# Rescheduling the projection-phase prologue: input load order, filter-network pacing, and moving the row-scale broadcast into the Hyena/attention phase

A Trainium2 kernel in Tile, reviewed for correctness before it was run.

## The reference

~~~python
import math
import jax, jax.numpy as jnp
from jax import lax
import numpy as np
D_MODEL = 2048
BATCH = 1
SEQ = 256
DEPTH = 1
HYENA_WIDTH = 1024
CONV_WIDTH = 3
FILTER_EMB_DIM = 33
FILTER_HIDDEN = 64
DECAY_TARGET = 1e-2
FAST_DECAY_PCT = 0.3
SLOW_DECAY_PCT = 1.5
DECAY_SHIFT = 0.05
N_HEADS = 8
QK_NOPE_DIM = 128
QK_ROPE_DIM = 64
V_HEAD_DIM = 128
Q_LORA_RANK = 512
KV_LORA_RANK = 256
ROPE_THETA = 10000.0
Q_BLOCK = 128
ATTN_WIDTH = N_HEADS * V_HEAD_DIM
MIX_WIDTH = HYENA_WIDTH + ATTN_WIDTH
IN_PROJ_WIDTH = 3 * HYENA_WIDTH + Q_LORA_RANK + KV_LORA_RANK + QK_ROPE_DIM
D_FF = 5632
NORM_EPS = 1e-6
kernel_name = "hybrid_hyena_mla_convffn_sandwich"
def _rmsnorm(x, gain):
    xf = x.astype(jnp.float32)
    y = xf * lax.rsqrt(jnp.mean(xf * xf, axis=-1, keepdims=True) + NORM_EPS)
    return (y * gain.astype(jnp.float32)).astype(x.dtype)
def _dwconv_centred(x, w, b):
    k = w.shape[0]
    half = k // 2
    s = x.shape[1]
    xp = jnp.pad(x, ((0, 0), (half, half), (0, 0)))
    return sum(xp[:, j:j + s] * w[j] for j in range(k)) + b
def _position_features(L):
    t = jnp.linspace(0.0, 1.0, L, dtype=jnp.float32)[:, None]
    bands = (FILTER_EMB_DIM - 1) // 2
    w = 2.0 * math.pi * jnp.arange(L, dtype=jnp.float32) / L
    f = jnp.linspace(1e-4, bands - 1, bands, dtype=jnp.float32)
    ang = w[:, None] * f[None, :]
    return t, jnp.concatenate([t, jnp.cos(ang), -jnp.sin(ang)], axis=-1)
def _implicit_filters(t, z, w1, b1, fr1, w2, b2, fr2, w3):
    f32 = jnp.float32
    L = t.shape[0]
    h = jnp.sin(fr1.astype(f32) * (z @ w1.astype(f32) + b1.astype(f32)))
    h = jnp.sin(fr2.astype(f32) * (h @ w2.astype(f32) + b2.astype(f32)))
    h = h @ w3.astype(f32)
    max_decay = math.log(DECAY_TARGET) / FAST_DECAY_PCT
    min_decay = math.log(DECAY_TARGET) / SLOW_DECAY_PCT
    deltas = jnp.abs(jnp.linspace(min_decay, max_decay, HYENA_WIDTH, dtype=f32))
    window = jnp.exp(-t * deltas[None, :]) + DECAY_SHIFT
    h = h.reshape(L, 2, HYENA_WIDTH) * window[:, None, :]
    h_fwd, h_bwd = h[:, 0], h[:, 1]
    return jnp.concatenate([h_fwd, jnp.zeros((1, HYENA_WIDTH), f32), h_bwd[1:][::-1]], axis=0)
def _bidir_long_conv(u, k2, bias):
    L = u.shape[1]
    n = 2 * L
    uf = jnp.fft.rfft(u.astype(jnp.float32), n=n, axis=1)
    kf = jnp.fft.rfft(k2, n=n, axis=0)
    y = jnp.fft.irfft(uf * kf[None], n=n, axis=1)[:, :L]
    return (y + u.astype(jnp.float32) * bias.astype(jnp.float32)).astype(u.dtype)
def _rope(x, cos, sin):
    x1, x2 = jnp.split(x, 2, axis=-1)
    return x * cos + jnp.concatenate([-x2, x1], axis=-1) * sin
def _mla(c_q, c_kv, k_pe, q_norm_gain, w_uq, kv_norm_gain, w_ukv, cos, sin):
    B, S, _ = c_q.shape
    dqk = QK_NOPE_DIM + QK_ROPE_DIM
    q = (_rmsnorm(c_q, q_norm_gain) @ w_uq).reshape(B, S, N_HEADS, dqk)
    q_nope, q_pe = q[..., :QK_NOPE_DIM], q[..., QK_NOPE_DIM:]
    kv = (_rmsnorm(c_kv, kv_norm_gain) @ w_ukv).reshape(B, S, N_HEADS, QK_NOPE_DIM + V_HEAD_DIM)
    k_nope, v = kv[..., :QK_NOPE_DIM], kv[..., QK_NOPE_DIM:]
    q_pe = _rope(q_pe, cos[:, None, :], sin[:, None, :])
    k_pe = _rope(k_pe, cos, sin)
    q = jnp.concatenate([q_nope, q_pe], axis=-1)
    k = jnp.concatenate([k_nope, jnp.broadcast_to(k_pe[:, :, None, :], (B, S, N_HEADS, QK_ROPE_DIM))], axis=-1)
    scale = dqk ** -0.5
    nb = S // Q_BLOCK
    qb = q.reshape(B, nb, Q_BLOCK, N_HEADS, dqk).transpose(1, 0, 2, 3, 4)
    def attend(q_blk):
        s = jnp.einsum('bqhd,bkhd->bhqk', q_blk, k).astype(jnp.float32) * scale
        p = jax.nn.softmax(s, axis=-1).astype(v.dtype)
        return jnp.einsum('bhqk,bkhd->bqhd', p, v)
    o = lax.map(attend, qb)
    return o.transpose(1, 0, 2, 3, 4).reshape(B, S, ATTN_WIDTH)
def setup_inputs(seed: int = 0) -> dict:
    key = jax.random.key(seed)
    ks = jax.random.split(key, 32)
    f32 = jnp.float32
    def nrm(k, shape, scale):
        return jax.random.normal(k, shape, f32) * scale
    def gain(k, n):
        return 1.0 + 0.05 * jax.random.normal(k, (DEPTH, n), f32)
    return {
        "x": nrm(ks[0], (BATCH, SEQ, D_MODEL), 1.0),
        "pre_mix_gain": gain(ks[1], D_MODEL),
        "w_in": nrm(ks[2], (DEPTH, D_MODEL, IN_PROJ_WIDTH), D_MODEL ** -0.5),
        "hyena_conv_w": nrm(ks[3], (DEPTH, CONV_WIDTH, 3 * HYENA_WIDTH), CONV_WIDTH ** -0.5),
        "hyena_conv_b": nrm(ks[4], (DEPTH, 3 * HYENA_WIDTH), 0.02),
        "filt_w1": nrm(ks[5], (DEPTH, FILTER_EMB_DIM, FILTER_HIDDEN), FILTER_EMB_DIM ** -0.5),
        "filt_b1": nrm(ks[6], (DEPTH, FILTER_HIDDEN), 0.02),
        "filt_freq1": 1.0 + 0.1 * jax.random.normal(ks[7], (DEPTH, FILTER_HIDDEN), f32),
        "filt_w2": nrm(ks[8], (DEPTH, FILTER_HIDDEN, FILTER_HIDDEN), FILTER_HIDDEN ** -0.5),
        "filt_b2": nrm(ks[9], (DEPTH, FILTER_HIDDEN), 0.02),
        "filt_freq2": 1.0 + 0.1 * jax.random.normal(ks[10], (DEPTH, FILTER_HIDDEN), f32),
        "filt_w3": nrm(ks[11], (DEPTH, FILTER_HIDDEN, 2 * HYENA_WIDTH), FILTER_HIDDEN ** -0.5),
        "hyena_bias": nrm(ks[12], (DEPTH, HYENA_WIDTH), 0.5),
        "q_norm_gain": gain(ks[13], Q_LORA_RANK),
        "w_uq": nrm(ks[14], (DEPTH, Q_LORA_RANK, N_HEADS * (QK_NOPE_DIM + QK_ROPE_DIM)), Q_LORA_RANK ** -0.5),
        "kv_norm_gain": gain(ks[15], KV_LORA_RANK),
        "w_ukv": nrm(ks[16], (DEPTH, KV_LORA_RANK, N_HEADS * (QK_NOPE_DIM + V_HEAD_DIM)), KV_LORA_RANK ** -0.5),
        "hyena_out_gain": gain(ks[17], HYENA_WIDTH),
        "attn_out_gain": gain(ks[18], ATTN_WIDTH),
        "w_out": nrm(ks[19], (DEPTH, MIX_WIDTH, D_MODEL), MIX_WIDTH ** -0.5),
        "post_mix_gain": gain(ks[20], D_MODEL),
        "pre_ffn_gain": gain(ks[21], D_MODEL),
        "w_up": nrm(ks[22], (DEPTH, D_MODEL, 2 * D_FF), D_MODEL ** -0.5),
        "ffn_conv_w": nrm(ks[23], (DEPTH, CONV_WIDTH, D_FF), CONV_WIDTH ** -0.5),
        "ffn_conv_b": nrm(ks[24], (DEPTH, D_FF), 0.02),
        "w_down": nrm(ks[25], (DEPTH, D_FF, D_MODEL), D_FF ** -0.5),
        "post_ffn_gain": gain(ks[26], D_MODEL),
    }
def reference(x, pre_mix_gain, w_in, hyena_conv_w, hyena_conv_b, filt_w1, filt_b1, filt_freq1,
              filt_w2, filt_b2, filt_freq2, filt_w3, hyena_bias, q_norm_gain, w_uq, kv_norm_gain,
              w_ukv, hyena_out_gain, attn_out_gain, w_out, post_mix_gain, pre_ffn_gain, w_up,
              ffn_conv_w, ffn_conv_b, w_down, post_ffn_gain):
    B, S, _ = x.shape
    pos = jnp.arange(S, dtype=jnp.float32)
    inv_freq = 1.0 / (ROPE_THETA ** (jnp.arange(0, QK_ROPE_DIM, 2, dtype=jnp.float32) / QK_ROPE_DIM))
    ang = pos[:, None] * inv_freq[None, :]
    ang = jnp.concatenate([ang, ang], axis=-1)
    cos = jnp.cos(ang).astype(x.dtype)
    sin = jnp.sin(ang).astype(x.dtype)
    t, z = _position_features(S)
    h = x
    for l in range(DEPTH):
        xn = _rmsnorm(h, pre_mix_gain[l])
        proj = xn @ w_in[l]
        o1 = 3 * HYENA_WIDTH
        o2 = o1 + Q_LORA_RANK
        o3 = o2 + KV_LORA_RANK
        xh, c_q, c_kv, k_pe = proj[..., :o1], proj[..., o1:o2], proj[..., o2:o3], proj[..., o3:]
        xh = _dwconv_centred(xh, hyena_conv_w[l], hyena_conv_b[l])
        x0 = xh[..., :HYENA_WIDTH]
        x1 = xh[..., HYENA_WIDTH:2 * HYENA_WIDTH]
        v = xh[..., 2 * HYENA_WIDTH:]
        k2 = _implicit_filters(t, z, filt_w1[l], filt_b1[l], filt_freq1[l], filt_w2[l], filt_b2[l],
                               filt_freq2[l], filt_w3[l])
        y_hyena = x0 * _bidir_long_conv(x1 * v, k2, hyena_bias[l])
        y_attn = _mla(c_q, c_kv, k_pe, q_norm_gain[l], w_uq[l], kv_norm_gain[l], w_ukv[l], cos, sin)
        mixed = jnp.concatenate([_rmsnorm(y_hyena, hyena_out_gain[l]),
                                 _rmsnorm(y_attn, attn_out_gain[l])], axis=-1) @ w_out[l]
        h = h + _rmsnorm(mixed, post_mix_gain[l])
        hn = _rmsnorm(h, pre_ffn_gain[l])
        gu = hn @ w_up[l]
        g = _dwconv_centred(gu[..., :D_FF], ffn_conv_w[l], ffn_conv_b[l])
        u = gu[..., D_FF:]
        f = (jax.nn.gelu(g, approximate=True) * u) @ w_down[l]
        h = h + _rmsnorm(f, post_ffn_gain[l])
    return h
_drawn_inputs = setup_inputs
def setup_inputs(seed=0):
    import zlib
    import numpy as np
    out = dict(_drawn_inputs(seed))
    spreads = {}
    factors = {'hyena_conv_b': 2.808, 'filt_b1': 3.223, 'ffn_conv_b': 5.011}
    for name, (base, spread) in spreads.items():
        noise = np.random.default_rng([zlib.crc32(name.encode()), seed]).standard_normal(out[name].shape)
        drawn = base * np.exp(spread * noise) if base else spread * noise
        out[name] = __import__('jax').numpy.asarray(drawn.astype(out[name].dtype))
    for name, factor in factors.items():
        out[name] = (out[name] * factor).astype(out[name].dtype)
    return out
~~~

## The kernel before

This version passed the check below.

Parts that the change does not touch are left out, as marked.

~~~python
import math
from contextlib import ExitStack
import numpy as np
import concourse.bacc as bacc
import concourse.bass as bass
import concourse.tile as tile
from concourse import mybir
from concourse.bass_utils import run_bass_kernel_spmd
from concourse.masks import make_identity
F32 = mybir.dt.float32
F32R = mybir.dt.float32r
AF = mybir.ActivationFunctionType
ALU = mybir.AluOpType
AX = mybir.AxisListType
P = 128
D = 2048
S = 256
KD = D // P
HW = 1024
NH = 8
RQ = 512
RKV = 256
ROPE = 64
DFF = 5632
NF = DFF // P
EPS = 1e-6
EMB = 33
FH = 64
SCALE = (128 + ROPE) ** -0.5
MAGIC = 12582912.0
# ... lines 31 to 33 left out
PI_LO = 3.1415925
V_PREMIX = 0
V_HCW = 16
V_HCB = 88
V_HBIAS = 112
V_QG = 120
V_KVG = 124
V_HG = 126
V_AG = 134
V_FCW = 142
V_FCB = 274
V_ALL = 318
def _body(ctx, tc, a):
# ... lines 47 to 49 left out
    const = ctx.enter_context(tc.tile_pool(name="const", bufs=1))
    wp = ctx.enter_context(tc.tile_pool(name="wp", bufs=4))
    psA = ctx.enter_context(tc.tile_pool(name="psA", bufs=2, space=bass.MemoryType.PSUM))
    psB = ctx.enter_context(tc.tile_pool(name="psB", bufs=3, space=bass.MemoryType.PSUM))
    psC = ctx.enter_context(tc.tile_pool(name="psC", bufs=3, space=bass.MemoryType.PSUM))
    def acc(name):
        return psA.tile([P, 512], F32, tag="acc", name=name)
    def mi(name):
        return psB.tile([P, 512], F32, tag="mi", name=name)
    def mj(name):
        return psC.tile([P, 512], F32, tag="mj", name=name)
    vec = const.tile([P, V_ALL], F32, name="vec")
    ident = const.tile([P, P], F32, name="ident")
    ones = const.tile([P, P], F32, name="ones")
    neghalf = const.tile([P, 1], F32, name="neghalf")
    def vc(i):
        return vec[:, i : i + 1]
    def split(dst, src):
        nc.scalar.copy(dst[0], src)
        nc.vector.tensor_sub(dst[1], src, dst[0].bitcast(F32))
    def split_scaled(hi, lo, src, g):
        ins = box["act"] = nc.scalar.activation(hi, src, AF.Copy, scale=g)
        box["dve"] = nc.vector.scalar_tensor_tensor(lo, src, g, hi.bitcast(F32), op0=ALU.mult, op1=ALU.subtract)
        return ins
    def mm3(ps, lh, ll, rh, rl, first, last):
        ins = nc.tensor.matmul(ps, lhsT=lh, rhs=rh, start=first, stop=False)
        nc.tensor.matmul(ps, lhsT=lh, rhs=rl, start=False, stop=False)
        nc.tensor.matmul(ps, lhsT=ll, rhs=rh, start=False, stop=last)
        return ins
    def wmm(ps, wh, wl, xt, first, last):
        nc.tensor.matmul(ps, lhsT=wh, rhs=xt, start=first, stop=False)
        nc.tensor.matmul(ps[:, :, 0, :], lhsT=wl, rhs=xt[:, :, 0, :], start=False, stop=last)
    def wm3(ps, wh, wl, xt, first, last):
        nc.tensor.matmul(ps, lhsT=wh, rhs=xt[:, :, 0, :], start=first, stop=False)
        nc.tensor.matmul(ps, lhsT=wh, rhs=xt[:, :, 1, :], start=False, stop=False)
        nc.tensor.matmul(ps, lhsT=wl, rhs=xt[:, :, 0, :], start=False, stop=last)
    def as4(ps):
        return ps.rearrange("p (b j t) -> p b j t", b=2, j=2)
    def join(dst, ps4, pool, tag, name, eng):
        d = dst.rearrange("p (b t) -> p b t", b=2)
        if eng is nc.vector:
            lo = pool.tile([P, 2, P], F32, tag=tag, name=name, bufs=2)
            nc.scalar.copy(lo, ps4[:, :, 1, :])
            nc.vector.tensor_add(d, ps4[:, :, 0, :], lo)
        else:
            both = pool.tile([P, 2, 2, P], F32, tag=tag, name=name, bufs=1)
            nc.scalar.copy(both, ps4)
            nc.gpsimd.tensor_tensor(d, both[:, :, 0, :], both[:, :, 1, :], op=ALU.add)
    def load(src, n, name):
        raw = wp.tile([P, 1024], F32, tag="raw", name=name)
        nc.sync.dma_start(raw[:, :n], src)
        return raw
    def split_w(raw, n, name, pool=None, cut=None):
        pool = pool or wp
        h = pool.tile([P, 1024], F32R, tag="wh", name=name + "h")
        l = pool.tile([P, 1024], F32R, tag="wl", name=name + "l")
        box["cast"] = nc.scalar.copy(h[:, :n], raw[:, :n])
        for e, o in ((nc.vector, slice(0, cut or n)), (nc.gpsimd, slice(cut or n, n))):
            if o.start < n:
                box["lo"] = e.tensor_tensor(l[:, o], raw[:, o], h[:, o].bitcast(F32), op=ALU.subtract)
        return h, l
    def stage(src, n, name, pool=None, cut=None):
        return split_w(load(src, n, name), n, name, pool, cut)
    def rms_scale(ss, n, name, pool, bufs=4):
        v = pool.tile([P, 1], F32, tag="rv", name=name + "v", bufs=bufs)
        nc.vector.tensor_scalar(v, ss, 1.0 / n, EPS, op0=ALU.mult, op1=ALU.add)
        r = pool.tile([P, 1], F32, tag="rr", name=name + "r", bufs=bufs)
        nc.gpsimd.tensor_tensor(r, v, neghalf, op=ALU.pow)
        return r
    def bcast_rows(ps, r, b, pool, nm):
        dg = pool.tile([P, P], F32, tag="dg", name=f"dg{nm}{b}", bufs=2)
        nc.vector.tensor_scalar(dg, ident, r, None, op0=ALU.mult)
        nc.tensor.matmul(ps[:, b * P : (b + 1) * P], lhsT=ones, rhs=dg, start=True, stop=True)
    chains = []
    box = {}
    def pause(n):
        for _ in range(n):
            yield
    def turn():
        for c in list(chains):
            if next(c, False) is False:
                chains.remove(c)
    make_identity(nc, ident)
    l_stack = es()
    yp = l_stack.enter_context(tc.tile_pool(name="yp", bufs=1, side="left"))
    spec = l_stack.enter_context(tc.tile_pool(name="spec", bufs=1, side="left"))
    xTp = l_stack.enter_context(tc.tile_pool(name="xTp", bufs=1, side="left"))
    xT = [xTp.tile([P, 2, 2, P], F32R, name=f"xT{k}") for k in range(KD)]
    ya = [yp.tile([P, S], F32, name=f"ya{i}") for i in range(8)]
    yh = [yp.tile([P, S], F32, name=f"yh{i}") for i in range(8)]
    sqa = yp.tile([P, S], F32, name="sqa")
    sqh = yp.tile([P, S], F32, name="sqh")
    rbx = yp.tile([P, S], F32, name="rbx")
    rope = yp.tile([P, 2, 2, ROPE], F32, name="rope")
    tabk = spec.tile([P, 2, 2, P], F32, name="tabk")
    tabf = [spec.tile([P, 2, 2, P], F32R, name=f"tabf{i}") for i in range(2)]
    tabi = spec.tile([P, 2, 2, P], F32, name="tabi")
    h2 = spec.tile([P, S], F32R, name="h2")
    pre_stack = es()
    pre = pre_stack.enter_context(tc.tile_pool(name="pre", bufs=1, side="right"))
    x = a["x"]
    zT = pre.tile([EMB, S], F32, name="zT")
    fv = pre.tile([P, 4], F32, name="fv")
    fw1 = pre.tile([EMB, P], F32, name="fw1")
    fw2 = pre.tile([FH, P], F32, name="fw2")
    nc.vector.memset(ones, 1.0)
    nc.vector.memset(neghalf, -0.5)
    sqx = pre.tile([P, S], F32, name="sqx")
    xraw = pre.tile([P, KD, 2, P], F32, name="xraw")
    def load_xT(k0, k1):
        nc.sync.dma_start(xraw[:, k0:k1].rearrange("p k b t -> p k (b t)"), a["xT"][:, k0:k1])
    def split_x(k):
# ... lines 162 to 164 left out
    pk = [acc("pk0"), mi("pk1")]
    rx = []
    def square_x(k):
        src = xraw[:, k].rearrange("p b t -> p (b t)")
        if k == 0:
            nc.scalar.activation(sqx, src, AF.Square)
        else:
            t = pre.tile([P, S], F32, tag="sqt", name=f"sqx{k}", bufs=2)
            with tc.issue_after(box["cast"].ins):
                nc.scalar.activation(t, src, AF.Square)
            nc.gpsimd.tensor_tensor(sqx, sqx, t, op=ALU.add)
    def row_scales():
        for k in range(KD):
            square_x(k)
            if k > 2:
                yield
        ps = mj("ssx")
        for b in range(2):
            nc.tensor.matmul(ps[:, b : b + 1], lhsT=sqx[:, b * P : (b + 1) * P], rhs=ones[:, 0:1],
                             start=True, stop=True)
        for b in range(2):
            rx.append(rms_scale(ps[:, b : b + 1], D, f"rx{b}", yp))
        yield
        prb = mj("prb")
        for b in range(2):
            bcast_rows(prb, rx[b], b, pre, "x")
        nc.scalar.copy(rbx, prb[:, :S])
    def sin_layer(ps, i, name, h):
        arg = pre.tile([P, S], F32, tag="sarg", name=name + "a")
        nc.vector.tensor_scalar(arg, ps, fv[:, 2 * i : 2 * i + 1], fv[:, 2 * i + 1 : 2 * i + 2],
                                op0=ALU.add, op1=ALU.mult)
        kk = pre.tile([P, S], F32, tag="skk", name=name + "k")
        nc.vector.tensor_scalar(kk, arg, 1.0 / (2 * math.pi), MAGIC, op0=ALU.mult, op1=ALU.add)
        nc.vector.tensor_scalar(kk, kk, -MAGIC, None, op0=ALU.add)
        for c in (C1, C2, C3):
            nc.vector.scalar_tensor_tensor(arg, kk, -c, arg, op0=ALU.mult, op1=ALU.add)
        nc.vector.tensor_scalar(arg, arg, PI_LO, -PI_LO, op0=ALU.min, op1=ALU.max)
        nc.scalar.activation(h, arg, AF.Sin)
    def filter_net():
        yield
        for t, nm in ((zT, "zT"), (fw1, "filt_w1"), (fv, "fvec"), (fw2, "filt_w2")):
            nc.sync.dma_start(t, a[nm])
        yield from pause(7)
        p1 = mj("f1")
        nc.tensor.matmul(p1[:, :S], lhsT=fw1, rhs=zT, start=True, stop=True)
        h1 = pre.tile([P, S], F32, name="h1")
        sin_layer(p1[:, :S], 0, "s1", h1)
        nc.sync.dma_start(rope, a["rope"])
        raw = pre.tile([P, 512], F32, name="tab_f")
        nc.sync.dma_start(raw, a["tab_f"])
        for t, nm in ((tabk, "tab_k"), (tabi, "tab_i")):
            nc.sync.dma_start(t.rearrange("p a b c -> p (a b c)"), a[nm])
        yield from pause(3)
        p2 = mj("f2")
        nc.tensor.matmul(p2[:, :S], lhsT=fw2, rhs=h1[:FH], start=True, stop=True)
        hf = pre.tile([P, S], F32, name="hf")
        sin_layer(p2[:, :S], 1, "s2", hf)
        hh = pre.tile([P, S], F32R, name="hh")
        nc.scalar.copy(hh, hf)
        nc.scalar.copy(h2[:FH], hf[:FH])
        nc.vector.tensor_sub(h2[FH:], hf[FH:], hh[FH:].bitcast(F32))
        yield
        split([t.rearrange("p a b c -> p (a b c)") for t in tabf], raw)
        yield
    raws = {}
    def load_wm(k):
        raws[k] = load(a["w_mla"][k], 832, f"wm{k}")
    load_xT(0, 1)
    nc.scalar.dma_start(vec, a["vec"])
    load_wm(0)
    warm = pre.tile([P, 1], F32, name="warm")
    nc.scalar.copy(warm, neghalf)
    for _ in range(11):
        nc.tensor.matmul(pk[1][:, :P], lhsT=ones, rhs=ones, start=True, stop=True)
    load_wm(1)
    load_xT(1, 4)
    load_wm(2)
    load_wm(3)
    load_xT(4, 8)
    split_x(0)
    chains.extend([row_scales(), filter_net()])
    wm = {}
    for k in range(KD):
        if k >= 4:
            load_wm(k)
        with tc.issue_after(evac[k].ins):
            wm[k] = split_w(raws[k], 832, f"wm{k}")
        if k + 1 < KD:
            with tc.issue_after(box["cast"].ins), tc.issue_after(box["lo"].ins):
                split_x(k + 1)
        wh, wl = wm[k]
        for b in range(2):
            for ps, c0, c1 in ((pq[b], 0, 512), (pk[b], 512, 832)):
                box["mla"] = mm3(ps[:, : c1 - c0], xT[k][:, b, 0, :], xT[k][:, b, 1, :],
                                 wh[:, c0:c1], wl[:, c0:c1], k == 0, k == KD - 1)
        if k in (1, 4):
            load_xT(8 + 4 * (k // 4), 12 + 4 * (k // 4))
        turn()
    assert not chains
    pre_stack.close()
    hy = l_stack.enter_context(tc.tile_pool(name="hy", bufs=1, side="left"))
    at_stack = es()
    at = at_stack.enter_context(tc.tile_pool(name="at", bufs=1, side="right"))
    cT = [at.tile([P, 2, 2, P], F32R, name=f"cT{k}") for k in range(6)]
    kpr = [[at.tile([P, S], F32R, name=f"kpr{h}{j}") for j in range(2)] for h in range(2)]
    def rotate(dst, src, b, n, pool):
        cosv = rope[:, b, 0, :].unsqueeze(1).to_broadcast((P, n, ROPE))
        sin1 = rope[:, b, 1, 0:32].unsqueeze(1).to_broadcast((P, n, 32))
        sin2 = rope[:, b, 1, 32:64].unsqueeze(1).to_broadcast((P, n, 32))
        t = pool.tile([P, n, ROPE], F32, tag="rot", name="rot", bufs=2)
        nc.vector.tensor_tensor(dst, src, cosv, op=ALU.mult)
        nc.vector.tensor_tensor(t[:, :, 0:32], src[:, :, 32:64], sin1, op=ALU.mult)
        nc.vector.tensor_tensor(t[:, :, 32:64], src[:, :, 0:32], sin2, op=ALU.mult)
        nc.vector.tensor_add(dst, dst, t)
    def latents():
        lat = []
        for b in range(2):
            tq = at.tile([P, 512], F32, tag="p", name=f"latq{b}", bufs=2)
            tk = at.tile([P, 320], F32, tag="qs", name=f"latk{b}", bufs=2)
            nc.scalar.activation(tq, pq[b], AF.Copy, scale=rx[b])
            nc.scalar.activation(tk, pk[b][:, 0:320], AF.Copy, scale=rx[b])
            lat.append((tq, tk))
        rr = []
        krs = []
        for b in range(2):
            tq, tk = lat[b]
            ss = [at.tile([P, 1], F32, tag="lss", name=f"lss{b}{i}", bufs=4) for i in range(2)]
            j = at.tile([P, 512], F32, tag="qT0", name=f"lj{b}")
            nc.scalar.activation(j, tq, AF.Square, accum_out=ss[0])
            j = at.tile([P, 512], F32, tag="kT0", name=f"lj2{b}")
            nc.scalar.activation(j[:, 0:256], tk[:, 0:256], AF.Square, accum_out=ss[1])
            rr.append((rms_scale(ss[0], RQ, f"rq{b}", at), rms_scale(ss[1], RKV, f"rk{b}", at)))
        for b in range(2):
            tq, tk = lat[b]
            nc.vector.tensor_scalar(tq, tq, rr[b][0], None, op0=ALU.mult)
            nc.vector.tensor_scalar(tk[:, 0:256], tk[:, 0:256], rr[b][1], None, op0=ALU.mult)
            kr = at.tile([P, 2, 2 * ROPE], F32, tag="kr", name=f"kr{b}", bufs=2)
            nc.gpsimd.memset(kr, 0.0)
            rotate(kr[:, 0:1, 0:ROPE], tk[:, 256:320].unsqueeze(1), b, 1, at)
            nc.vector.tensor_copy(kr[:, 1, ROPE:], kr[:, 0, 0:ROPE])
            krs.append(kr)
        yield from pause(2)
        def turn_c(ps, ks):
            for b in range(2):
                tq, tk = lat[b]
                for j, k in enumerate(ks):
                    nc.tensor.transpose(ps[j // 2][:, (j % 2) * S + b * P : (j % 2) * S + (b + 1) * P],
                                        (tq if k < 4 else tk)[:, k % 4 * P : (k % 4 + 1) * P], ident)
            for j, k in enumerate(ks):
                src = ps[j // 2][:, (j % 2) * S : (j % 2 + 1) * S].rearrange("p (b t) -> p b t", b=2)
                split_scaled(cT[k][:, :, 0, :], cT[k][:, :, 1, :], src, vc(V_QG + k))
        turn_c([mi("cps0"), mi("cps1")], range(4))
        yield from pause(2)
        turn_c([mi("cps2")], (4, 5))
        kpT = mi("kpT")
        for b in range(2):
            for h in range(2):
                nc.tensor.transpose(kpT[:, h * S + b * P : h * S + (b + 1) * P], krs[b][:, h, :], ident)
        for h in range(2):
            split(kpr[h], kpT[:, h * S : (h + 1) * S])
        yield
    def attn_q(g):
        wh, wl = stage(a["w_uqn"][g], 1024, f"wuq{g}")
        qT = [at.tile([P, 512], F32R, tag=f"qT{j}", name=f"qT{g}{j}") for j in range(2)]
# ... lines 329 to 335 left out
    def attn_rope(gg):
# ... lines 337 to 344 left out
        for b in range(2):
            qs = at.tile([P, S], F32, tag="qrs", name=f"qrs{gg}{b}", bufs=2)
# ... lines 347 to 350 left out
    def attn_kv(g):
        wkv = stage(a["w_ukv"][g], 1024, f"wkv{g}")
        kT = [at.tile([P, 512], F32R, tag=f"kT{j}", name=f"kT{g}{j}") for j in range(2)]
        v = at.tile([P, 512], F32, tag="v", name=f"v{g}", bufs=2)
# ... lines 355 to 362 left out
        for b in range(2):
            for k in range(2):
                o = k * 512 + 256
                mm3(vps[:, b * S : (b + 1) * S], cT[4 + k][:, b, 0, :], cT[4 + k][:, b, 1, :],
                    wkv[0][:, o : o + 256], wkv[1][:, o : o + 256], k == 0, k == 1)
        nc.scalar.copy(v, vps)
        return kT, v
    def attn_turn(g, qss):
        qr = [at.tile([P, S], F32R, tag=f"qr{j}", name=f"qr{g}{j}") for j in range(2)]
        rT = mi(f"qrT{g}")
        for b in range(2):
            nc.tensor.transpose(rT[:, b * P : (b + 1) * P], qss[b][:, (g % 2) * P : (g % 2 + 1) * P], ident)
        split(qr, rT[:, 0:S])
        return qr
    def attn_scores(g, h, qT, qr, kT):
        sc = mi(f"sc{g}{h}")
        for b in range(2):
            o = sc[:, b * S : (b + 1) * S]
            c = h * S + b * P
            mm3(o, qT[0][:, c : c + P], qT[1][:, c : c + P],
                kT[0][:, h * S : (h + 1) * S], kT[1][:, h * S : (h + 1) * S], True, False)
            mm3(o, qr[0][:, b * P : (b + 1) * P], qr[1][:, b * P : (b + 1) * P],
                kpr[h][0], kpr[h][1], False, True)
        mx = at.tile([P, 2], F32, tag="mx", name=f"mx{g}{h}", bufs=2)
        nc.vector.reduce_max(mx, sc.rearrange("p (b k) -> p b k", b=2), axis=AX.X)
        nc.vector.tensor_scalar(mx, mx, -SCALE, None, op0=ALU.mult)
        p = at.tile([P, 2, S], F32, tag="p", name=f"p{g}{h}", bufs=2)
        sm = at.tile([P, 2], F32, tag="sm", name=f"sm{g}{h}", bufs=2)
# ... lines 391 to 397 left out
    def attn_pT(g, h, p):
# ... lines 399 to 403 left out
        ph = at.tile([P, 512], F32, tag=f"ph{h}", name=f"ph{g}{h}", bufs=2)
# ... lines 405 to 444 left out
    def square_sum(dst, y, i, nm):
        if i == 0:
            nc.scalar.activation(dst, y, AF.Square)
        else:
            t = yp.tile([P, S], F32, tag="sqt", name=f"sq{nm}{i}", bufs=2)
            nc.scalar.activation(t, y, AF.Square)
            nc.gpsimd.tensor_tensor(dst, dst, t, op=ALU.add)
    def conv3(dst, src, wv, bv):
        nc.scalar.activation(dst, src, AF.Identity, bias=vc(bv), scale=vc(wv + 1))
        nc.vector.scalar_tensor_tensor(dst[:, 1:], src[:, : S - 1], vc(wv), dst[:, 1:],
                                       op0=ALU.mult, op1=ALU.add)
        nc.vector.scalar_tensor_tensor(dst[:, : S - 1], src[:, 1:], vc(wv + 2), dst[:, : S - 1],
                                       op0=ALU.mult, op1=ALU.add)
    cv = {}
    def filt_load(i):
        w3 = hy.tile([P, 512], F32, tag="w3", name=f"w3{i}")
        for half in range(2):
            nc.sync.dma_start(w3[half * FH : (half + 1) * FH], a["w3"][i])
        wins = []
        for par in range(2):
            win = hy.tile([P, 512], F32, tag=f"win{par}", name=f"win{i}{par}")
# ... lines 466 to 468 left out
    def filt_w(i, w3):
        w3h, w3l = [hy.tile([P, 512], F32R, tag=f"uT{j}", name=f"w3{i}{j}") for j in range(2)]
        nc.scalar.copy(w3h, w3)
        nc.vector.tensor_sub(w3l, w3, w3h.bitcast(F32))
        return w3h, w3l
    def filt_time(i, w3h, w3l, wins):
        hls = []
        for par in range(2):
            ph = mj(f"h3{i}{par}")
            hp = h2[:, par * P : (par + 1) * P]
            nc.tensor.matmul(ph, lhsT=hp, rhs=w3h, start=True, stop=False)
            nc.tensor.matmul(ph, lhsT=hp, rhs=w3l, start=False, stop=True)
            hw = hy.tile([P, 2, S], F32, tag=f"p{1 + par}", name=f"hw{i}{par}")
            nc.vector.tensor_mul(hw.rearrange("p d c -> p (d c)"), ph, wins[par])
            sd = hy.tile([P, 2, S], F32, tag=f"PM{par}", name=f"sd{i}{par}")
# ... lines 484 to 487 left out
    def filt_freq(i, hls):
        eo = []
        for par in range(2):
            ps = mj(f"K{i}{par}")
            for cs in range(2):
                nc.tensor.matmul(ps[:, cs * S : (cs + 1) * S], lhsT=tabk[:, par, cs, :],
                                 rhs=hls[par][:, cs, :], start=True, stop=True)
            eo.append(ps)
        o = hy.tile([P, 512], F32, tag="p1", name=f"Ko{i}")
        nc.scalar.mul(o, eo[1], 1.0 / S)
        K = [hy.tile([P, 2, S], F32, tag=f"K{ft}", name=f"K{i}{ft}") for ft in range(2)]
        for ft, op in ((0, ALU.add), (1, ALU.subtract)):
            nc.vector.scalar_tensor_tensor(K[ft].rearrange("p c n -> p (c n)"), eo[0], 1.0 / S, o,
                                           op0=ALU.mult, op1=op)
        return K
    def hyena_tail(i, gi, c, ps):
        z = hy.tile([P, S], F32, tag="z", name=f"z{i}{gi}{c}", bufs=2)
        nc.vector.tensor_mul(z, ps, rbx)
        t = hy.tile([P, S], F32, tag=f"cv{gi}{c}", name=f"cv{i}{gi}{c}", bufs=2 if gi == 1 else 1)
        ch = (1, 2, 0)[gi] * 8 + 2 * i + c
        conv3(t, z, V_HCW + 3 * ch, V_HCB + ch)
        cv[i, gi, c] = t
        if gi == 1:
            nc.vector.tensor_tensor(t, t, cv[i, 0, c], op=ALU.mult)
    def conv_turn(i):
        uT = [hy.tile([P, 2, S], F32R, tag=f"uT{j}", name=f"uT{i}{j}") for j in range(2)]
        pt = mj(f"uTp{i}")
        for par in range(2):
            for c in range(2):
                nc.tensor.transpose(pt[:, par * S + c * P : par * S + (c + 1) * P],
                                    cv[i, 1, c].rearrange("p (t e) -> p e t", e=2)[:, par, :], ident)
        split([t.rearrange("p a b -> p (a b)") for t in uT], pt)
        return uT
    def conv_freq(i, uT, K):
        eo = []
        for par in range(2):
            ps = mj(f"AB{i}{par}")
            for cs in range(2):
                mm3(ps[:, cs * S : (cs + 1) * S], tabf[0][:, par, cs, :], tabf[1][:, par, cs, :],
                    uT[0][:, par, :], uT[1][:, par, :], True, True)
            eo.append(ps)
        o = hy.tile([P, 512], F32, tag="p1", name=f"ABo{i}")
        nc.scalar.copy(o, eo[1])
        PM = [hy.tile([P, 2, S], F32, tag=f"PM{ft}", name=f"PM{i}{ft}") for ft in range(2)]
        for ft, op in ((0, ALU.add), (1, ALU.subtract)):
            nc.vector.tensor_tensor(PM[ft].rearrange("p c n -> p (c n)"), eo[0], o, op=op)
        for ft in range(2):
            p1 = hy.tile([P, 2, S], F32, tag="p1", name=f"p1{i}{ft}")
            p2 = hy.tile([P, 2, S], F32, tag="p2", name=f"p2{i}{ft}")
            nc.vector.tensor_tensor(p1, PM[ft], K[ft][:, 0:1, :].to_broadcast((P, 2, S)), op=ALU.mult)
            nc.vector.tensor_tensor(p2, PM[ft], K[ft][:, 1:2, :].to_broadcast((P, 2, S)), op=ALU.mult)
            nc.vector.tensor_tensor(PM[ft][:, 0, :], p1[:, 0, :], p2[:, 1, :], op=ALU.subtract)
            nc.vector.tensor_tensor(PM[ft][:, 1, :], p1[:, 1, :], p2[:, 0, :], op=ALU.add)
        return PM
    def conv_halves(i, PM):
        Y = []
        for par, op in ((0, ALU.add), (1, ALU.subtract)):
            w = hy.tile([P, 2, S], F32, tag=f"Y{par}", name=f"W{i}{par}")
# ... lines 546 to 548 left out
    def conv_back(i, Y):
        ps = mj(f"yc{i}")
        for par in range(2):
            for cs in range(2):
                nc.tensor.matmul(ps[:, par * S : (par + 1) * S], lhsT=tabi[:, par, cs, :],
                                 rhs=Y[par][:, cs, :], start=cs == 0, stop=cs == 1)
        yc = hy.tile([P, 2, S], F32, tag="w3", name=f"ycs{i}")
        nc.scalar.copy(yc.rearrange("p e c -> p (e c)"), ps)
        return yc
    def conv_gate(i, yc):
        pt = mj(f"ycT{i}")
        for c in range(2):
            for par in range(2):
                nc.tensor.transpose(pt[:, c * S + par * P : c * S + (par + 1) * P],
                                    yc[:, par, c * P : (c + 1) * P], ident)
        for c in range(2):
# ... lines 565 to 567 left out
            nc.vector.scalar_tensor_tensor(uv, uv, vc(V_HBIAS + n),
                                           pt[:, c * S : (c + 1) * S].rearrange("p (e t) -> p e t", e=2),
                                           op0=ALU.mult, op1=ALU.add)
            nc.vector.tensor_tensor(yh[n], u, cv[i, 2, c], op=ALU.mult)
            square_sum(sqh, yh[n], n, "h")
    gated = []
    def gate_chain(i, yc):
        yield
        while (i, 2, 1) not in cv:
            yield
        conv_gate(i, yc)
        gated.append(i)
    def hyena_chain():
        w3, wins = filt_load(0)
        yield
        w3s = filt_w(0, w3)
        yield from pause(2)
        hls = filt_time(0, *w3s, wins)
        yield from pause(2)
        K = filt_freq(0, hls)
        uT = None
        for i in range(4):
            yield
            if uT is None:
                while (i, 1, 1) not in cv:
                    yield
                yield from pause(2)
                uT = conv_turn(i)
            yield from pause(2)
            PM = conv_freq(i, uT, K)
            uT = None
# ... lines 599 to 601 left out
            Y = conv_halves(i, PM)
            if i < 3:
                w3s = filt_w(i + 1, w3)
            yield from pause(3)
            chains.append(gate_chain(i, conv_back(i, Y)))
            if i < 3:
                yield
                hls = filt_time(i + 1, *w3s, wins)
                yield from pause(3)
                K = filt_freq(i + 1, hls)
                if (i + 1, 1, 1) in cv:
                    uT = conv_turn(i + 1)
        while len(gated) < 4:
            yield
        yield from pause(2)
        yield from channel_norm(sqh, yh, V_HG, mix[8:16], "h", mj)
    def channel_norm(sq, ys, gv, mix, nm, ps):
        rb = ps(f"rb{nm}")
        ps = ps(f"css{nm}")
        for b in range(2):
            nc.tensor.matmul(ps[:, b : b + 1], lhsT=sq[:, b * P : (b + 1) * P], rhs=ones[:, 0:1],
                             start=True, stop=True)
        r = [rms_scale(ps[:, b : b + 1], 1024, f"rn{nm}{b}", mixp) for b in range(2)]
        yield
        if nm == 'a':
            yield
        for b in range(2):
            bcast_rows(rb, r[b], b, mixp, "n" + nm)
        for i in range(8):
            nc.vector.scalar_tensor_tensor(ys[i], ys[i], vc(gv + i), rb[:, 0:S], op0=ALU.mult, op1=ALU.mult)
            split((mix[i][:, 0, :], mix[i][:, 1, :]), ys[i])
    mix_stack = es()
    def attention_chain():
        nonlocal mixp, mix
        yield from latents()
        yield from attention()
        yield from pause(2)
        at_stack.close()
        mixp = mix_stack.enter_context(tc.tile_pool(name="mixp", bufs=1, side="right"))
        mix = [mixp.tile([P, 2, S], F32R, name=f"mix{k}") for k in range(KD)]
        yield from channel_norm(sqa, ya, V_AG, mix[0:8], "a", mi)
    mixp = mix = None
    att = attention_chain()
    chains += [att, hyena_chain()]
    next(att)
    order = [(0, 0), (0, 1), (1, 0), (0, 2), (1, 1), (2, 0),
             (2, 1), (1, 2), (3, 0), (3, 1), (2, 2), (3, 2)]
    for i, gi in order:
        for c in range(2):
            ps = acc(f"hi{i}{gi}{c}")[:, :S]
            for kh in range(2):
                wh, wl = stage(a["w_hy"][i, gi, c, kh], 1024, f"why{i}{gi}{c}{kh}")
                for kk in range(8):
                    k = kh * 8 + kk
                    wm3(ps, wh[:, kk * P : (kk + 1) * P], wl[:, kk * P : (kk + 1) * P], xT[k],
                        k == 0, k == KD - 1)
                if kh == 1:
                    hyena_tail(i, gi, c, ps)
                turn()
    assert att not in chains
    def row_units(wname, nk, half, lT, ps, hold, held):
        for k in range(nk):
            w = stage(a[wname][half, k], 1024, f"{wname}{half}{k}")
            for b in range(2):
                if b == 1 and k >= nk - hold:
                    held.append((k, w))
                    continue
# ... lines 669 to 674 left out
    def row_finish(ps, half, b, c, gain, tmp, ssq, pool):
        o = half * 1024 + c * 512
        n = half * 2 + c
        j = pool.tile([P, 512], F32, tag="junk", name=f"j{half}{b}{c}", bufs=1)
        nc.scalar.activation(j, ps[b][c], AF.Square, accum_out=ssq[b][:, n : n + 1])
        r = None
        with es() as after:
            if n == 3:
                v = pool.tile([P, 1], F32, tag="rv", name=f"rw{b}v", bufs=4)
                ins = nc.vector.tensor_scalar(v, ssq[b][:, 3:4], 1.0 / D, box.pop(f"part{b}"),
                                              op0=ALU.mult, op1=ALU.add)
                r = pool.tile([P, 1], F32, tag="rr", name=f"rw{b}r", bufs=4)
                nc.gpsimd.tensor_tensor(r, v, neghalf, op=ALU.pow)
                after.enter_context(tc.issue_after(ins.ins))
            nc.vector.tensor_mul(tmp[b][:, o : o + 512], ps[b][c], gain[:, o : o + 512])
        if n == 2:
            part = pool.tile([P, 1], F32, tag="rp", name=f"rp{b}", bufs=2)
            nc.vector.reduce_sum(part, ssq[b][:, 0:3], axis=AX.X)
            nc.vector.tensor_scalar(part, part, 1.0 / D, EPS, op0=ALU.mult, op1=ALU.add)
            box[f"part{b}"] = part
        return r
    def row_banks(half, nm):
        new = ((mj, mj), (mj, mi)) if half else ((acc, acc), (mi, mi))
        return [[new[b][c](f"{nm}{b}{c}") for c in range(2)] for b in range(2)]
    def row_r(ssq, n, nm, pool):
        ss = pool.tile([P, 1], F32, tag="rss", name=nm + "ss", bufs=2)
        nc.vector.reduce_sum(ss, ssq, axis=AX.X)
        return rms_scale(ss, n, nm, pool)
    psw = row_banks(0, "wo0")
    units = row_units("w_out", KD, 0, mix, psw, 0, None)
    for _ in range(8):
        next(units)
        turn()
    while chains:
        turn()
    l_stack.close()
    hp = ctx.enter_context(tc.tile_pool(name="hp", bufs=1, side="left"))
    h = [hp.tile([P, D], F32, name=f"h{b}") for b in range(2)]
    rb2 = hp.tile([P, S], F32, name="rb2")
    hn_stack = es()
    hnp = hn_stack.enter_context(tc.tile_pool(name="hnp", bufs=1, side="left"))
    hnTq = [hnp.tile([P, 4, 2, 2, P], F32R, name=f"hnT{c}") for c in range(4)]
    hnT = [hnTq[k // 4][:, k % 4] for k in range(KD)]
    pm_stack = es()
    pm = pm_stack.enter_context(tc.tile_pool(name="pm", bufs=1, side="left"))
    up0 = pm_stack.enter_context(tc.tile_pool(name="up0", bufs=4, side="left"))
    gbm = pm.tile([P, D], F32, name="gbm")
    nc.gpsimd.dma_start(gbm, a["post_mix_gain"].partition_broadcast(P))
    gbn = pm.tile([P, D], F32, name="gbn")
# ... lines 724 to 726 left out
    tmp = [pm.tile([P, D], F32, name=f"tmp{b}") for b in range(2)]
    ssq = [pm.tile([P, 4], F32, name=f"ssq{b}") for b in range(2)]
    ss2 = [pm.tile([P, 4], F32, name=f"ss2{b}") for b in range(2)]
# ... lines 730 to 734 left out
    def post_mix(b, r1):
        for c in range(4):
            o = slice(c * 512, (c + 1) * 512)
            nc.vector.scalar_tensor_tensor(h[b][:, o], tmp[b][:, o], r1, h[b][:, o],
                                           op0=ALU.mult, op1=ALU.add)
            hg = tmp[b][:, o]
            nc.gpsimd.tensor_tensor(hg, h[b][:, o], gbn[:, o], op=ALU.mult)
            pt = (mj if c % 2 and b == 0 else mi)(f"hT{b}{c}")
            for i in range(4):
                nc.tensor.transpose(pt[:, i * P : (i + 1) * P], hg[:, i * P : (i + 1) * P], ident)
            pt = pt.rearrange("p (k t) -> p k t", k=4)
            hi, lo = hnTq[c][:, :, b, 0, :], hnTq[c][:, :, b, 1, :]
            box[b, c, 0] = box["act"] = nc.scalar.copy(hi, pt)
            box[b, c, 1] = nc.vector.tensor_sub(lo, pt, hi.bitcast(F32))
            yield
    def squares2(b):
        for c in range(4):
            j = pm.tile([P, 512], F32, tag="junk", name=f"j2{b}{c}", bufs=1)
            with tc.issue_after(box["act"].ins):
                nc.scalar.activation(j, h[b][:, c * 512 : (c + 1) * 512], AF.Square,
                                     accum_out=ss2[b][:, c : c + 1])
    HOLD = 4
# ... lines 757 to 764 left out
    for i, (c, (k, w)) in enumerate((c, kw) for c in range(2) for kw in held):
        row_emit(psw[1][c], mix, k, 1, w, c, KD)
        if i == HOLD - 1:
            row_finish(psw, 1, 1, 0, gbm, tmp, ssq, pm)
        if i % 2 and i > 4:
            next(chain, None)
    r1 = row_finish(psw, 1, 1, 1, gbm, tmp, ssq, pm)
    mix_stack.close()
    fpa_stack = es()
    fq = fpa_stack.enter_context(tc.tile_pool(name="fq", bufs=2, side="right"))
    fpa = fpa_stack.enter_context(tc.tile_pool(name="fpa", bufs=1, side="right"))
    NFA = 12
    fT = [fpa.tile([P, 2, S], F32R, name=f"fT{k}") for k in range(NFA)]
    def up_tail(n, pg, pu):
        g = fq.tile([P, S], F32, tag="g", name=f"g{n}")
        u = fq.tile([P, S], F32, tag="u", name=f"u{n}")
        join(g, pg, fq, "jl", f"jg{n}", nc.vector)
        nc.gpsimd.tensor_tensor(g, g, rb2, op=ALU.mult)
        join(u, pu, fq, "jl", f"ju{n}", nc.vector)
        nc.gpsimd.tensor_tensor(u, u, rb2, op=ALU.mult)
        t = fq.tile([P, S], F32, tag="t", name=f"t{n}")
# ... lines 786 to 819 left out
    for n in range(1, NF):
        if n == 4:
            fpb = fpa_stack.enter_context(tc.tile_pool(name="fpb", bufs=1, side="right"))
            fT += [fpb.tile([P, 2, S], F32R, name=f"fT{k}") for k in range(NFA, NF)]
# ... lines 824 to 839 left out
    fin = ctx.enter_context(tc.tile_pool(name="fin", bufs=1, side="left"))
    gbf = fin.tile([P, D], F32, name="gbf")
    nc.gpsimd.dma_start(gbf, a["post_ffn_gain"].partition_broadcast(P))
    tmpf = [fin.tile([P, D], F32, name=f"tmpf{b}") for b in range(2)]
    ssf = [fin.tile([P, 4], F32, name=f"ssf{b}") for b in range(2)]
# ... lines 845 to 867 left out
def _tables():
    f32 = np.float32
    L = S
# ... lines 871 to 944 left out
def kernel(**inputs):
# ... lines 946 to 949 left out
    for k, v in arrays.items():
        feed["in_" + k] = v
        a[k] = nc.dram_tensor("in_" + k, v.shape, mybir.dt.from_np(v.dtype), kind="ExternalInput").ap()
    a["out"] = nc.dram_tensor("out_y", (S, D), F32, kind="ExternalOutput").ap()
# ... lines 954 to 958 left out
~~~

## The change

The change keeps the tensor engine better fed during the latent-projection loop. It loads `xT` in finer pieces closer to use, splits the `vec` load, and pins the filter-network matmuls and sine layers behind the projection work with `tc.issue_after`. The broadcast of the per-row RMS scale into `rbx` leaves the projection loop and becomes its own chain, `row_scale_tile`, beside attention and Hyena. Extra yields in the attention `channel_norm` spread its vector work over more turns.

~~~diff
--- before.py
+++ after.py
@@ -183,41 +183,40 @@
             nc.tensor.matmul(ps[:, b : b + 1], lhsT=sqx[:, b * P : (b + 1) * P], rhs=ones[:, 0:1],
                              start=True, stop=True)
         for b in range(2):
             rx.append(rms_scale(ps[:, b : b + 1], D, f"rx{b}", yp))
-        yield
-        prb = mj("prb")
-        for b in range(2):
-            bcast_rows(prb, rx[b], b, pre, "x")
-        nc.scalar.copy(rbx, prb[:, :S])
     def sin_layer(ps, i, name, h):
         arg = pre.tile([P, S], F32, tag="sarg", name=name + "a")
-        nc.vector.tensor_scalar(arg, ps, fv[:, 2 * i : 2 * i + 1], fv[:, 2 * i + 1 : 2 * i + 2],
-                                op0=ALU.add, op1=ALU.mult)
+        with tc.issue_after(box["lo"].ins):
+            nc.vector.tensor_scalar(arg, ps, fv[:, 2 * i : 2 * i + 1], fv[:, 2 * i + 1 : 2 * i + 2],
+                                    op0=ALU.add, op1=ALU.mult)
         kk = pre.tile([P, S], F32, tag="skk", name=name + "k")
         nc.vector.tensor_scalar(kk, arg, 1.0 / (2 * math.pi), MAGIC, op0=ALU.mult, op1=ALU.add)
         nc.vector.tensor_scalar(kk, kk, -MAGIC, None, op0=ALU.add)
         for c in (C1, C2, C3):
             nc.vector.scalar_tensor_tensor(arg, kk, -c, arg, op0=ALU.mult, op1=ALU.add)
         nc.vector.tensor_scalar(arg, arg, PI_LO, -PI_LO, op0=ALU.min, op1=ALU.max)
         nc.scalar.activation(h, arg, AF.Sin)
     def filter_net():
-        yield
+        yield from pause(2)
         for t, nm in ((zT, "zT"), (fw1, "filt_w1"), (fv, "fvec"), (fw2, "filt_w2")):
             nc.sync.dma_start(t, a[nm])
-        yield from pause(7)
+        yield from pause(3)
         p1 = mj("f1")
-        nc.tensor.matmul(p1[:, :S], lhsT=fw1, rhs=zT, start=True, stop=True)
+        with tc.issue_after(box["mla"].ins):
+            nc.tensor.matmul(p1[:, :S], lhsT=fw1, rhs=zT, start=True, stop=True)
         h1 = pre.tile([P, S], F32, name="h1")
         sin_layer(p1[:, :S], 0, "s1", h1)
+        yield from pause(3)
         nc.sync.dma_start(rope, a["rope"])
         raw = pre.tile([P, 512], F32, name="tab_f")
         nc.sync.dma_start(raw, a["tab_f"])
+        yield
         for t, nm in ((tabk, "tab_k"), (tabi, "tab_i")):
             nc.sync.dma_start(t.rearrange("p a b c -> p (a b c)"), a[nm])
-        yield from pause(3)
         p2 = mj("f2")
-        nc.tensor.matmul(p2[:, :S], lhsT=fw2, rhs=h1[:FH], start=True, stop=True)
+        with tc.issue_after(box["mla"].ins):
+            nc.tensor.matmul(p2[:, :S], lhsT=fw2, rhs=h1[:FH], start=True, stop=True)
         hf = pre.tile([P, S], F32, name="hf")
         sin_layer(p2[:, :S], 1, "s2", hf)
         hh = pre.tile([P, S], F32R, name="hh")
         nc.scalar.copy(hh, hf)
@@ -229,19 +228,20 @@
     raws = {}
     def load_wm(k):
         raws[k] = load(a["w_mla"][k], 832, f"wm{k}")
     load_xT(0, 1)
-    nc.scalar.dma_start(vec, a["vec"])
+    nc.scalar.dma_start(vec[:, :V_HCW], a["vec"][:, :V_HCW])
     load_wm(0)
+    nc.scalar.dma_start(vec[:, V_HCW:], a["vec"][:, V_HCW:])
     warm = pre.tile([P, 1], F32, name="warm")
     nc.scalar.copy(warm, neghalf)
     for _ in range(11):
         nc.tensor.matmul(pk[1][:, :P], lhsT=ones, rhs=ones, start=True, stop=True)
+    load_xT(1, 2)
     load_wm(1)
-    load_xT(1, 4)
+    load_xT(2, 4)
     load_wm(2)
     load_wm(3)
-    load_xT(4, 8)
     split_x(0)
     chains.extend([row_scales(), filter_net()])
     wm = {}
     for k in range(KD):
@@ -256,10 +256,10 @@
         for b in range(2):
             for ps, c0, c1 in ((pq[b], 0, 512), (pk[b], 512, 832)):
                 box["mla"] = mm3(ps[:, : c1 - c0], xT[k][:, b, 0, :], xT[k][:, b, 1, :],
                                  wh[:, c0:c1], wl[:, c0:c1], k == 0, k == KD - 1)
-        if k in (1, 4):
-            load_xT(8 + 4 * (k // 4), 12 + 4 * (k // 4))
+        if k in (0, 3, 6):
+            load_xT(4 + 4 * (k // 3), 8 + 4 * (k // 3))
         turn()
     assert not chains
     pre_stack.close()
     hy = l_stack.enter_context(tc.tile_pool(name="hy", bufs=1, side="left"))
@@ -576,8 +576,14 @@
         while (i, 2, 1) not in cv:
             yield
         conv_gate(i, yc)
         gated.append(i)
+    def row_scale_tile():
+        yield
+        prb = mj("prb")
+        for b in range(2):
+            bcast_rows(prb, rx[b], b, hy, "x")
+        nc.scalar.copy(rbx, prb[:, :S])
     def hyena_chain():
         w3, wins = filt_load(0)
         yield
         w3s = filt_w(0, w3)
@@ -629,8 +635,10 @@
             bcast_rows(rb, r[b], b, mixp, "n" + nm)
         for i in range(8):
             nc.vector.scalar_tensor_tensor(ys[i], ys[i], vc(gv + i), rb[:, 0:S], op0=ALU.mult, op1=ALU.mult)
             split((mix[i][:, 0, :], mix[i][:, 1, :]), ys[i])
+            if nm == "a" and i in (1, 3, 5):
+                yield
     mix_stack = es()
     def attention_chain():
         nonlocal mixp, mix
         yield from latents()
@@ -641,9 +649,9 @@
         mix = [mixp.tile([P, 2, S], F32R, name=f"mix{k}") for k in range(KD)]
         yield from channel_norm(sqa, ya, V_AG, mix[0:8], "a", mi)
     mixp = mix = None
     att = attention_chain()
-    chains += [att, hyena_chain()]
+    chains += [att, row_scale_tile(), hyena_chain()]
     next(att)
     order = [(0, 0), (0, 1), (1, 0), (0, 2), (1, 1), (2, 0),
              (2, 1), (1, 2), (3, 0), (3, 1), (2, 2), (3, 2)]
     for i, gi in order:
~~~

## The check

The check is the build for the chip, then a run in the instruction-level simulator with its race detector on. The run must end, and the outputs must be finite and agree with the reference within bounds. The ways it can end:

A. it passes
B. a data race: two accesses to the same memory (SBUF, PSUM or DRAM) that nothing orders, a PSUM bank conflict among them
C. a semaphore race: a wait that different increments can meet, or an increment or clear that is not ordered with a wait and can change what the wait sees
D. deadlock or hang: instructions wait on each other for ever, whether the build finds the cycle, the simulator stops, or the run times out
E. NaN or inf turns up in an output or on the way
F. wrong values: finite, but they differ from the reference by more than the check allows
G. a read of memory that was never written or still holds another tile's data, or an access out of bounds
H. the build refuses the kernel: no space, an operand or instruction that the hardware rules do not allow, or a check of the builder such as low-precision accumulation
I. the chip stops the program with an error

## The review, before the run

**Input loads.** `row_scales` squares blocks 0..3 on turn 0 and block k+3 on turn k. `split_x(k + 1)` runs in trip k. The new loads bring 0, 1 and 2..3 before the loop, then 4..7 at k=0, 8..11 at k=3 and 12..15 at k=6, each before that trip's `turn()`. The earliest uses are block 4 at turn 1, block 8 at turn 5 and block 12 at turn 9. All are traced after their loads. Safe.

**Vec halves.** Columns `[:V_HCW]` and `[V_HCW:]` cover the tile without overlap. Safe.

**Chain counts in the k loop.** `row_scales` does its sums on turn 13 and ends there. `filter_net` issues its loads on turn 2, `p1` on turn 5, the rope and `tab_f` loads on turn 8, `p2` on turn 9 and the table split on turn 10, and it ends on turn 11. `assert not chains` holds after 16 turns.

**Issue edges.** `box["lo"]` is the VectorE subtract, because `cut` is None and the GpSimd half is skipped. `box["mla"]` is an earlier PE matmul. Both edges point backwards in code order on the same engine, and no slot that the two earlier instructions need waits on the pinned ones, so they close no cycle. `p1` and `p2` are in `mj` banks. The open `pk` group is in `acc` and `mi` banks, so no `start=True` clears another group's bits.

**PSUM slots.** `mj` has three buffers. The loop now uses `f1`, `f2` and `ssx`, and `prb` joins the Hyena phase, where it is released after its copy. Safe.

**SBUF space.** `dg` (2 × 512 B per partition) moves from `pre` to `hy`. The visible tiles of `const`, `wp`, `yp`, `spec`, `xTp`, `hy` and `at` come to about 206 KB per partition. The usable space is 208 KiB, about 213 KB. It is tight, and hidden lines could add more, but it probably fits.

**Extra yields in `channel_norm`.** They cost attention three turns out of 48 before `assert att not in chains`. The body of `attention()` is hidden, so a small risk remains.

**`rbx`: the least trustworthy place.** It used to be written on turn 14 of the projection loop, before any Hyena work was traced. Its only visible write is now `nc.scalar.copy(rbx, prb[:, :S])` in `row_scale_tile`, behind a leading `yield`. Its reader is `nc.vector.tensor_mul(z, ps, rbx)` in `hyena_tail`.

Tracing the start of the Hyena loop:
- `chains += [att, row_scale_tile(), hyena_chain()]`, then `next(att)`, advances only attention.
- Tile (0,0), c=0, kh=0: weights and matmuls, then the first `turn()`. `row_scale_tile` runs only to its `yield` and emits nothing.
- Same tile, kh=1: matmuls, then `if kh == 1: hyena_tail(i, gi, c, ps)`. This emits the multiply that reads `rbx`.
- Only then comes the second `turn()`, which emits the two `bcast_rows` and the copy into `rbx`.

So the first `hyena_tail` is recorded before any write of `rbx`. Tile derives dependencies from recorded order, so it sees a write after a read and makes the copy wait for the multiply. It has no producer to make the multiply wait for. Scheduling cannot repair this, because the WAR edge fixes the wrong order.

No earlier tile used those `yp` bytes, so the multiply reads memory that was never written, which the simulator holds as NaN. If nothing stopped that read, the NaN would pass through `conv3` into `cv[0,0,0]`, the gated product, `sqh` and the whole row normalisation. Later tails, from c=1 on, read a correct `rbx`.

Removing the leading `yield` would put the write on turn 1, ahead of the first tail. The remaining doubt is how it is reported: as an unwritten read, as NaN downstream, or as a build complaint about a tile read before its first write.

Chances: A 4, B 2, C 1, D 5, E 17, F 3, G 61, H 6, I 1.

Forecast: G

## The result

The version read memory that it had not written, or went out of bounds.

~~~text
RuntimeError: Attempt to read data for sbuf tensor rbx_121 (id: 44) accessed memory that's uninitialized
~~~

## The repair

A later version passed the same check. Against the failing version:

~~~diff
--- before.py
+++ after.py
@@ -572,23 +572,23 @@
             square_sum(sqh, yh[n], n, "h")
     gated = []
     def gate_chain(i, yc):
         yield
         while (i, 2, 1) not in cv:
             yield
         conv_gate(i, yc)
         gated.append(i)
     def row_scale_tile():
-        yield
         prb = mj("prb")
         for b in range(2):
             bcast_rows(prb, rx[b], b, hy, "x")
         nc.scalar.copy(rbx, prb[:, :S])
+        yield
     def hyena_chain():
         w3, wins = filt_load(0)
         yield
         w3s = filt_w(0, w3)
         yield from pause(2)
         hls = filt_time(0, *w3s, wins)
         yield from pause(2)
         K = filt_freq(0, hls)
         uT = None
~~~

## Which parts matter

Each of these was run through the same check:

- only the part of the repair at lines 586 to 586 (from `def hyena_chain():`) of the failing version: read memory that it had not written, or went out of bounds, as before

## Why

**Cause.** The change takes the write of `rbx` out of `row_scales` and puts it in `row_scale_tile`. There the body stands behind a leading `yield`:

`def row_scale_tile():` / `yield` / `prb = mj("prb")` … `nc.scalar.copy(rbx, prb[:, :S])`

The first visible reader is `nc.vector.tensor_mul(z, ps, rbx)` in `hyena_tail`. It depends on that copy, but nothing makes the copy come first in recorded order.

**Order of events.** `chains += [att, row_scale_tile(), hyena_chain()]` only creates the generators. `next(att)` advances attention alone. The loop over `order` starts with tile (0, 0) and c=0:

1. With `kh` = 0, the matmuls are recorded and then `turn()` runs. `row_scale_tile` reaches its `yield` and records nothing.
2. With `kh` = 1, the matmuls are recorded. `if kh == 1:` then calls `hyena_tail`, which records the multiply that reads `rbx`.
3. The `turn()` after that call resumes `row_scale_tile`, which records `bcast_rows` and the copy into `rbx`.

So the read is recorded one step before the only visible write. Tile derives its dependencies from recorded order. It can make the copy wait for the multiply, but it has no producer of `rbx` for which the multiply could wait. The bytes of `rbx` are unwritten at that read, and the simulator stops with "Attempt to read data for sbuf tensor rbx_121 (id: 44) accessed memory that's uninitialized".

In the version before, `row_scales` wrote `rbx` on turn 14 of the projection loop, before the loop over `order` began. That is why the read was safe there.

**Repair.** Two edits are made: the leading `yield` goes, and a `yield` is added after the copy. With the leading one gone, the first `turn()`, at `kh` = 0, records the broadcast and the copy. Step 2 then reads a tile whose write is already recorded, and Tile orders the read behind it. This is a cure: the dependency now exists, and the multiply gets the right values.

The trailing `yield` does not cure anything alone. The run that added only that line (586) failed as before, because the leading `yield` still delayed the write to the second turn.

It is still needed in form. Without any `yield`, `row_scale_tile` would be a plain function: calling it would record its body at once and put `None` into `chains`, where `next(c, False)` would raise. Deleting only the leading `yield` was not run.

**Unrelated.** The finer `xT` loads, the split `vec` load, the `issue_after` edges, the new pauses in `filter_net` and the yields in `channel_norm` all stay in the version that passed.

**Not settled.** The message names the tensor, not the instruction. That the reader is the first `hyena_tail` follows from the code and from what the repair moves. Left-out lines could also use `rbx`.

## On a chip

Yes: the first `tensor_mul` would scale its block by whatever bytes lay in `rbx`, and the wrong block would pass through the gated product and `sqh` into the normalisation of every Hyena channel; nothing in the code shown would report it. This rests on the code and its recorded order; no skill page says what unwritten SBUF holds.

## The review in hindsight

The review was right, and the deciding step was walking the generators turn by turn: "So the first `hyena_tail` is recorded before any write of `rbx`." It placed the first `turn()` at kh=0, the tail at kh=1 before the second `turn()`, and concluded that Tile would then order the copy behind the read. The tool's message names that very tensor.

One step has a real flaw: "Removing the leading `yield` would put the write on turn 1, ahead of the first tail." That was the function's only `yield`. Removing it alone makes `row_scale_tile()` run when the list is built and leave `None` in `chains`, on which `next(c, False)` raises. The body and `turn()` show this without a run. The actual repair moves the `yield` to the end, which keeps the function a generator and puts the write on the first turn, as the review wanted.

## What to carry to other kernels

When a write moves into a generator that is advanced in turns, count the turns up to the write and up to the first read, and check whether the reader is recorded before or after `turn()` in its own trip. Tile orders by recorded order, so a read recorded ahead of its write gets no wait on that write; the write is merely held behind the read. A leading `yield` costs a whole turn, and adding yields after the write does not win it back.
